# A change to a kernel

A Trainium2 kernel in raw Bass. Each change is traced through the code before it is run; then its result is given, and at the end why.

## The inputs

From the reference program:

~~~python
D_MODEL = 1024
BATCH = 1
SEQ = 256
DEPTH = 2
CHUNK = 64
EPS = 1e-6
NEG_INF = -1e30
HEAD_DIM = 64
N_Q_HEADS = 8
N_KV_HEADS = 2
Q_WIDTH = N_Q_HEADS * HEAD_DIM
KV_WIDTH = N_KV_HEADS * HEAD_DIM
WINDOW = 128
WINDOW_CHUNKS = WINDOW // CHUNK
ROPE_THETA = 500000.0
ROT_DIM = HEAD_DIM // 4
LRU_WIDTH = D_MODEL // 2
LRU_BLOCKS = 8
LRU_BLOCK = LRU_WIDTH // LRU_BLOCKS
CONV_WIDTH = 4
LRU_C = 8.0
IN_SPLITS = (Q_WIDTH, Q_WIDTH + KV_WIDTH, Q_WIDTH + 2 * KV_WIDTH, Q_WIDTH + 2 * KV_WIDTH + LRU_WIDTH)
IN_WIDTH = Q_WIDTH + 2 * KV_WIDTH + 2 * LRU_WIDTH
MIX_WIDTH = Q_WIDTH + LRU_WIDTH
SSM_GROUP = 16
SSM_GROUPS = D_MODEL // SSM_GROUP
SSM_STATE = 64
DT_MIN = 0.001
DT_MAX = 0.1
N_GROUPS = 4
EXPERTS_PER_GROUP = 4
N_EXPERTS = N_GROUPS * EXPERTS_PER_GROUP
TOP_K = 2
D_FF_EXPERT = 512
N_AB = (DEPTH + 1) // 2
N_C = DEPTH // 2
kernel_name = "hybrid_swa_rglru_s5_hmoe_block"
~~~

The reference program's inputs, by name, type and shape:

~~~text
x: float32 [1, 256, 1024]
c: float32 [1, 1024]
positions: int32 [1, 256]
ada_w: float32 [2, 1024, 6144]
ada_b: float32 [2, 6144]
norm_mix_g: float32 [2, 1024]
norm_ffn_g: float32 [2, 1024]
ab_w_in: float32 [1, 1024, 1792]
ab_sinks: float32 [1, 8]
ab_conv_w: float32 [1, 4, 512]
ab_conv_b: float32 [1, 512]
ab_gate_a_w: float32 [1, 8, 64, 64]
ab_gate_a_b: float32 [1, 512]
ab_gate_x_w: float32 [1, 8, 64, 64]
ab_gate_x_b: float32 [1, 512]
ab_lambda: float32 [1, 512]
ab_w_out: float32 [1, 1024, 1024]
s5_a_re: float32 [1, 64, 64]
s5_a_im: float32 [1, 64, 64]
s5_log_dt: float32 [1, 64]
s5_b_re: float32 [1, 64, 64, 16]
s5_b_im: float32 [1, 64, 64, 16]
s5_c_re: float32 [1, 64, 16, 64]
s5_c_im: float32 [1, 64, 16, 64]
s5_d: float32 [1, 64, 16]
s5_glu_w: float32 [1, 1024, 2048]
s5_glu_b: float32 [1, 2048]
moe_wg: float32 [2, 1024, 4]
moe_bg: float32 [2, 4]
moe_we: float32 [2, 1024, 4, 4]
moe_be: float32 [2, 4, 4]
moe_w1: float32 [2, 16, 1024, 512]
moe_w3: float32 [2, 16, 1024, 512]
moe_w2: float32 [2, 16, 512, 1024]
final_g: float32 [1024]
~~~

## The kernel

This version passes the check below. Parts that the changes do not touch are left out, as marked.

~~~python
from contextlib import ExitStack
import concourse.bass as bass
from concourse import mybir
F32 = mybir.dt.float32
I32 = mybir.dt.int32
ALU = mybir.AluOpType
ACT = mybir.ActivationFunctionType
AX = mybir.AxisListType
P = 128
D = 1024
T = 256
NB = T // P
KD = D // P
HALF = 512
# ... lines 15 to 26 left out
KF = FF // P
# ... lines 28 to 30 left out
STATE, CH = 64, 16
NQT = 32
# ... lines 33 to 48 left out
AT = {key: n for n, key in enumerate(ORDER)}
# ... lines 50 to 63 left out
WORK = 14848
class Chain:
    def __init__(self, eng, sem):
        self.eng, self.sem, self.n, self.off = eng, sem, 0, 0
    def link(self, ins):
        ins.then_inc(self.sem, 1)
        self.n += 1
        self.eng.wait_ge(self.sem, self.off + self.n)
    def enter(self, i, per):
        self.off, self.start, self.per = i * per, self.n, per
    def leave(self, turns):
        assert self.n - self.start == self.per, (self.n - self.start, self.per)
        self.n, self.off = self.start + self.per * turns, 0
def build(nc, a, out):
    ctx = ExitStack()
    with ctx:
        def sb(name, shape, dt=F32):
            return ctx.enter_context(nc.sbuf_tensor(name, shape, dt))
        sems = {}
        def S(name):
            if name not in sems:
                sems[name] = ctx.enter_context(nc.semaphore(name))
            return sems[name]
        ring = sb("ring", [P, SLOTS, SLOT])
        x = sb("x", [P, NB, D])
        xhat = sb("xhat", [P, NB, D])
        hT = sb("hT", [P, KD, T])
        yg = sb("yg", [P, NG, D])
        grow = sb("grow", [P, D])
        ident = sb("ident", [P, P])
        ones = sb("ones", [P, P])
        before = sb("before", [P, P])
        slot_no = sb("slot_no", [P, P])
        cols = sb("cols", [P, N_ROWS])
        mod = sb("mod", [P, 2, 6, KD])
        modA = sb("modA", [P, 4, KD])
        adab = sb("adab", [P, 2, 6 * KD])
        stat = sb("stat", [P, 8])
        condc = sb("condc", [P, KD])
        wr_f = sb("wr_f", [P, 2 * KD * NR + 12])
        wr_sb = wr_f[:, 0:2 * KD * NR].rearrange("p (l k n) -> p l k n", l=2, k=KD)
        rb = sb("rb", [P, 2, NR])
        rt = sb("rt", [P, 320])
        rti = sb("rti", [P, 2 + NG], I32)
        slotv = sb("slotv", [P, P])[:, :]
        condz = sb("condz", [P, KD, 64])
        sel = sb("sel", [P, 32])[:, :]
        s5c = sb("s5c", [P, 9, NQT])
        work = sb("work", [P, WORK])
        PS = ctx.enter_context(nc.psum_tensor("PS", [P, 8, HALF], F32))
        bank = [PS[:, i, :] for i in range(8)]
        def w3(off, *dims):
            n = 1
            for d in dims:
                n *= d
            v = work[:, off:off + n]
            if len(dims) == 1:
                return v
            names = " ".join("abcd"[:len(dims)])
            return v.rearrange(f"p ({names}) -> p {names}", **dict(zip("abcd", dims)))
        aslot = w3(0, KD, HALF)
        arow0 = w3(KD * HALF, HALF)
        W0 = KD * HALF + HALF
        T0 = WORK - 4 * 2 * KD * P - KD * P
        rows = yg[0:N_ROWS, 0, 0:P]
        crow = yg[0:KD, 0, P:2 * P]
        brow = yg[0:6 * KD, 1, 0:2 * P].rearrange("r (l p) -> r l p", l=2)
        o = W0
        qkv = w3(o, NB, 768); o += NB * 768
        qT = w3(o, 4, T); o += 4 * T
        kT = w3(o, NKV, T); o += NKV * T
        xr = w3(o, LT, T); o += LT * T
        xc = w3(o, LT, T); o += LT * T
        gate = w3(o, LT, T); o += LT * T
        gaw = w3(o, 2, LT, P); o += 2 * LT * P
        rope = w3(o, 8, NB * RH); o += 8 * NB * RH
        rq = w3(o, 4, 10 * RH); o += 4 * 10 * RH
        smx = w3(o, 5, NB * NQ); o += 5 * NB * NQ
# ... lines 142 to 147 stand in the diff
        PT = yg[:, 3, :].rearrange("p (s n) -> p s n", n=HALF)
        P1 = xhat[:, :, :].rearrange("p b n -> p (b n)").rearrange("p (h n) -> p h n", n=T)
        k2 = xhat[:, 0, 0:HALF].rearrange("p (b n) -> p b n", b=NB)
        lr_t, lr_u = xr, qT
        o = 0
        pick = w3(o, NB, EPG, P); o += NB * EPG * P
        pickW = w3(o, NB, EPG, P); o += NB * EPG * P
        he = w3(o, 2, HALF); o += 2 * HALF
# ... lines 156 to 165 stand in the diff
        hg_hi = yg[:, 2:4, :].rearrange("p a (k n) -> p (a k) n", n=HALF)
        hg = [hg_lo[:, k, :] if k < 4 else hg_hi[:, k - 4, :] for k in range(KD)]
        pickT = grow[:, :].rearrange("p (e t) -> p e t", t=T)
        acc = [bank[4 + m] for m in range(4)]
        strips = pickW[:, :, :, :].rearrange("p b e n -> p (b e n)")[:, 0:T]
        krow = rt[:, 248:248 + 9 * (NG + 1)].rearrange("p (g n) -> p g n", n=9)
        kcur = rt[:, 293:302]
        most = rt[:, 302:306]
        worst = rt[:, 306:308]
        warm = rt[:, 319:320]
        by_bge = lambda ap: ap.rearrange("p (b g e) -> p b g e", b=NB, g=NG)
        sets10 = lambda ap: ap.rearrange("p (s e) -> p s e", e=EPG)
        sets_b = lambda ap: ap.rearrange("p (b s e) -> p b s e", b=NB, e=EPG)
        lg, less, oh1 = rt[:, 0:40], rt[:, 40:80], rt[:, 100:140]
        lane = rt[:, 0:40]
        mx1, key1 = rt[:, 80:90], rt[:, 90:100]
        second = rt[:, 140:172]
        member = rt[:, 140:172]
        mx2, oh2 = rt[:, 172:180], rt[:, 180:212]
        prio = rt[:, 212:216]
        exp_g, exp_2 = rt[:, 216:224], rt[:, 224:232]
        gsum, e2nd, wt1, wt2 = (rt[:, o_:o_ + NB] for o_ in (232, 234, 236, 238))
        gt = rt[:, 240:248].rearrange("p (b e) -> p b e", b=NB)
        o = T0
        G1 = w3(o, 2, KD, P); o += 2 * KD * P
        G0 = w3(o, 2, KD, P); o += 2 * KD * P
# ... lines 192 to 206 stand in the diff
        pr = [[prods[:, m, :] for m in range(4)],
              [prods[:, 4, :], prods[:, 5, :], yg[:, 0, 0:HALF], yg[:, 0, HALF:D]]]
        q_a = w3(o, 4, HALF); o += 4 * HALF
        diagD = w3(o, 2, P); o += 2 * P
        assert o <= T0, o
        qq = [q_a, xhat[:, :, :].rearrange("p b (h n) -> p (b h) n", n=HALF)]
        rot = ring[:, 4:6, :].rearrange("p s (k v n) -> p (s k) v n", v=2, n=HALF)
        rot_d = nc.dram_tensor("rot_tables", [P, KD, 2, HALF], F32).ap()
        actT = yg[:, 2:4, :].rearrange("p a (k t) -> p (a k) t", t=T)
        glub = yg[0:4, 1, HALF:D]
        arow1 = yg[:, 1, 0:HALF]
        fing = hT[:, 0:4, :].rearrange("p k t -> p (k t)")
        TABLES = ((2, 0, 0, 0), (2, 0, 1, 5), (2, 1, 0, 2), (2, 1, 1, 3),
                  (1, 0, 0, 0), (1, 1, 0, 1), (0, 0, 0, 2), (0, 1, 0, 0),
                  (1, 0, 1, 4), (1, 1, 1, 5), (0, 0, 1, 7), (0, 1, 1, 4))
        K0_BANK = (3, 6)
        GLU_PAIRS = ((0, 0), (0, 1), (1, 0), (1, 1))
        GLU_BANK = ((6, 5), (0, 1), (7, 4), (2, 3))
        BATCHES = ((0, ADA_FIRST), (ADA_FIRST, ADA_EARLY), (ADA_EARLY, ADA_ALL))
        arows = (arow0, arow0, arow1)
        def halves(tab):
            return [tab[u * 64:u * 64 + 64].rearrange("p k (q g c) -> p (k q) g c", g=2, c=CH)[:, :, u, :]
                    for u in range(2)]
        def col(name, k):
            at, n = ROWS[name]
            return cols[:, at + k:at + k + 1]
        def unit_dst(n):
            return ring[:, n % SLOTS, :]
        def ada_unit(u):
            if ADA_SLOT[u] == "a":
                return aslot
            return u3(ADA_SLOT[u])
        ada_turn = lambda u: 16 * (ADA_SLOT[:u].count(ADA_SLOT[u]) + 1)
        def loaded(eng, n, i=None):
            v = 16 * (n // SLOTS + 1)
            if n >= MOE_BASE[1] and (n - ADA_BASE) % SLOTS < 2:
                v -= 16
            eng.wait_ge(S(f"loaded{n % SLOTS}"), v if i is None else v + i * (16 * PER_GROUP // SLOTS))
        def u3(n, c=HALF):
            return ring[:, n % SLOTS, :].rearrange("p (k c) -> p k c", c=c)
        ada_v = a["ada_w"].rearrange("l (k p) n -> l p k n", p=P)
        w1_v = a["moe_w1"].rearrange("l e (k p) f -> l p e k f", p=P)
        w3_v = a["moe_w3"].rearrange("l e (k p) f -> l p e k f", p=P)
        w2_v = a["moe_w2"].rearrange("l e (k p) n -> l p e k n", p=P)
        moe_v = {"w1": w1_v, "w3": w3_v, "w2": w2_v}
        MAXG = NG - 1
        def moe_src(L, w, e):
            return moe_v[w][L, :, e, :, :]
        block = ctx.enter_context(nc.Block())
        @block.sync
        def _(sp_):
            reader = {0: ("q_ps", 2), 1: ("xr_ps", 1), 2: ("gate_ps", 1), 3: ("gate_ps", 2), 4: ("m_ps", 3),
                      5: ("m_ps", 4)}
            reader.update({ADA_BASE + j: ("ada_used", ADA_ALL - 1 + j) for j in range(2)})
            reader.update({GLU_BASE + j: ("glu_ps", 4 * (j // 2) + 3 + j % 2) for j in range(N_GLU)})
            signal = {"w1": "a_ps", "w3": "b_ps", "w2": "y_ps"}
            def free_slot(n):
                m = n - SLOTS
                if m < 0:
                    return
                if m in reader:
                    sp_.wait_ge(S(reader[m][0]), reader[m][1])
                else:
                    L = int(m >= MOE_BASE[1])
                    w, e = ORDER[(m - MOE_BASE[L]) % PER_GROUP]
                    sp_.wait_ge(S(signal[w]), 16 * L + EPG * ((m - MOE_BASE[L]) // PER_GROUP) + e + 1)
            def send(n, src, c, width):
                free_slot(n)
                sp_.dma_start(u3(n, c)[:, :, 0:width], src).then_inc(S(f"loaded{n % SLOTS}"), 16)
            def send_expert(L, j, group):
                w, e = ORDER[j]
                sp_.dma_start(u3(MOE_BASE[L] + j, D if w == "w2" else FF), moe_src(L, w, group * EPG + e)).then_inc(
                    S(f"loaded{(MOE_BASE[L] + j) % SLOTS}"), 16)
            def send_ada(u):
                earlier = [m for m in range(u) if ADA_SLOT[m] == ADA_SLOT[u]]
                if earlier:
                    sp_.wait_ge(S("ada_used"), earlier[-1] + 1)
                c0 = u % A_UNITS * HALF
                sp_.dma_start(ada_unit(u), ada_v[u // A_UNITS, :, :, c0:c0 + HALF]).then_inc(
                    S(f"ada_slot_{ADA_SLOT[u]}"), 16)
            win = a["ab_w_in"][0].rearrange("(k p) n -> p k n", p=P)
            for u in range(ADA_FIRST):
                send_ada(u)
            for j in range(N_WIN):
                w = min(HALF, IN_W - j * HALF)
                if j == 3:
                    send_ada(4)
                    sp_.wait_ge(S("ada_used"), 3)
                send(j, win[:, :, j * HALF:j * HALF + w], HALF, w)
            wout = a["ab_w_out"][0].rearrange("(k p) n -> p k n", p=P)
            slot_free = {7: ("q_ps", 2), 8: ("xr_ps", 1), 10: ("gate_ps", 1), 11: ("gate_ps", 2)}
            for u in range(5, ADA_EARLY):
                if u == 9:
                    for j in range(N_WOUT):
                        sp_.wait_ge(S("ada_used"), 5 + j)
                        send(N_WIN + j, wout[:, :, j * HALF:(j + 1) * HALF], HALF, HALF)
                if u in slot_free:
                    sp_.wait_ge(S(slot_free[u][0]), slot_free[u][1])
                send_ada(u)
            sp_.wait_ge(S("pv_done"), 6)
            for v, name in enumerate(("s5_c_re", "s5_c_im")):
                for u in range(2):
                    sp_.dma_start(Cn[:, v, :, u * 64:(u + 1) * 64],
                                  a[name][0].rearrange("(k g) c p -> (g c) k p", k=KD)).then_inc(S("cn_in"), 16)
            for L in range(2):
                n0 = MOE_BASE[L]
                for j in ((3, 0, 1, 2, 4, 5), range(SLOTS))[L]:
                    free_slot(n0 + j)
                    if L == 0 and j < 4:
                        sp_.wait_ge(S("ada_used"), (14, 15, 16, 12)[j])
                    send_expert(L, j, 0)
                with sp_.Fori(0, NG - 1) as i:
                    for half in range(2):
                        for j in range(SLOTS):
                            w, e = ORDER[j + (0 if half == 0 else SLOTS)]
                            sp_.wait_ge(S(signal[w]), 16 * L + e + 1 + i * EPG)
                            send_expert(L, j + (SLOTS if half == 0 else 0), i + half)
                for j in range(SLOTS, PER_GROUP):
                    free_slot(n0 + (NG - 1) * PER_GROUP + j)
                    send_expert(L, j, NG - 1)
                sp_.wait_ge(S("over_known"), L + 1)
                n_over = sp_.value_load(rti[0:1, 0:1], min_val=0, max_val=T)
                grp = sp_.value_load(rti[0:1, 1:2], min_val=0, max_val=MAXG)
                with sp_.If(n_over > 0):
                    with sp_.Fori(0, EPG // 2) as ee:
                        for j in range(SLOTS):
                            w = ("w1", "w3", "w2")[j % 3]
                            sp_.wait_ge(S(f"over_used{L}"), ee * SLOTS + (j + 1))
                            cw = D if w == "w2" else FF
                            sp_.dma_start(u3(j, cw), moe_src(L, w, grp * EPG + ee * 2 + j // 3)).then_inc(
                                S(f"over_in{L}_{j}"), 16)
                    sp_.wait_ge(S(f"over_used{L}"), SLOTS + 3 * EPG)
# ... lines 339 to 345 stand in the diff
                        send_ada(u)
                        if u == ADA_EARLY + 1:
                            for jj, q in enumerate((0, 2)):
                                send(GLU_BASE + jj, glu[:, :, q * HALF:(q + 1) * HALF], HALF, HALF)
                    for jj, q in ((2, 1), (3, 3)):
                        sp_.wait_ge(S("q_ready"), KD // 2 if jj == 2 else KD)
                        send(GLU_BASE + jj, glu[:, :, q * HALF:(q + 1) * HALF], HALF, HALF)
            for b in range(NB):
                sp_.wait_ge(S("out_ready"), b + 1)
                sp_.dma_start(out[0, b * P:(b + 1) * P, :], xhat[:, b, :]).then_inc(S("out_stored"), 16)
            sp_.wait_ge(S("out_stored"), 16 * NB)
        @block.gpsimd
        def _(pool):
            g = nc.gpsimd
            ch = Chain(pool, S("pool_order"))
            g.memset(wr_f[:, 2 * KD * NR:], 0.0)
            ch.link(g.memset(condz[:, :, :], 0.0))
            ch.link(g.memset(ident[:, :], 0.0))
            g.affine_select(out=ident[:, :], in_=ident[:, :], compare_op=ALU.not_equal, fill=1.0, base=0,
                            pattern=[[-1, P]], channel_multiplier=1).then_inc(S("ident_ready"), 1)
            ch.link(g.memset(ones[:, :], 1.0))
            ch.link(g.affine_select(out=before[:, :], in_=ones[:, :], compare_op=ALU.is_gt, fill=0.0, base=0,
                                    pattern=[[1, P]], channel_multiplier=-1))
            g.iota(slot_no[:, :], pattern=[[1, P]], base=0, channel_multiplier=0,
                   allow_small_or_imprecise_dtypes=True).then_inc(S("consts_ready"), 1)
            g.iota(slotv[:, :], pattern=[[1, P]], base=0, channel_multiplier=0,
                   allow_small_or_imprecise_dtypes=True).then_inc(S("consts_ready"), 1)
            pool.wait_ge(S("consts_ready"), 2)
            pool.dma_start(rti[:, 0:NB], a["positions"][0].rearrange("(b p) -> p b", p=P),
                           allow_slow_non_contiguous=True).then_inc(S("pos_in"), 16)
            s5_rows = a["s5_a_re"][0].rearrange("(q g) p -> q (g p)", g=2)
            pool.dma_start(s5i[0:NQT, 0, :], s5_rows).then_inc(S("s5_in"), 16)
            pool.dma_start(s5i[0:NQT, 1, :], a["s5_a_im"][0].rearrange("(q g) p -> q (g p)", g=2)).then_inc(
                S("s5_in"), 16)
            pool.dma_start(s5i[0:NQT, 2, 0:2], a["s5_log_dt"][0].rearrange("(q g) -> q g", g=2)).then_inc(
                S("s5_in"), 16)
            ch.link(g.memset(gaw[:, :, :, :], 0.0))
            pool.wait_ge(S("ada_used"), ADA_FIRST)
            for v, name in enumerate(("ab_gate_a_w", "ab_gate_x_w")):
                src = a[name][0].rearrange("(k b) d e -> b d k e", b=2)
                for b in range(2):
                    pool.dma_start(gaw[b * 64:(b + 1) * 64, v, :, b * 64:(b + 1) * 64], src[b]).then_inc(
                        S("gaw_in"), 16)
            pool.dma_start(sink[:, :], a["ab_sinks"].to_broadcast([P, NQ])).then_inc(S("small_in"), 16)
            for L in range(2):
                pool.dma_start(wr_sb[:, L, :, 0:NG], a["moe_wg"][L].rearrange("(k p) g -> p k g", p=P)).then_inc(
                    S("small_in"), 16)
                pool.dma_start(wr_sb[:, L, :, NG:], a["moe_we"][L].rearrange("(k p) g e -> p k (g e)", p=P)).then_inc(
                    S("small_in"), 16)
# ... lines 395 to 401 stand in the diff
            pool.wait_ge(S("lru_ready"), 1)
            pool.wait_ge(S("pv_done"), 6)
            g.memset(H1[:, :, :, :], 0.0).then_inc(S("h1_zero"), 1)
            g.memset(K0[:, :, :], 0.0)
# ... lines 406 to 412 stand in the diff
                pool.wait_ge(S("narrow_known"), L + 1)
                key = krow[:, 0:NG, 0:8].rearrange("p g (b e) -> p b g e", b=NB)
                mine = less[:, 0:32].rearrange("p (b g e) -> p b g e", b=NB, g=NG)
                pair = lane[:, 0:16].rearrange("p (b g e) -> p b g e", b=NB, g=2)
                above, excess = lane[:, 16:20], lane[:, 20:24]
                g.tensor_scalar(above, most, P + 0.5, None, ALU.is_gt)
                g.tensor_scalar(excess, most, -float(P), None, ALU.add)
                ch.link(g.tensor_scalar(mine, key, 1000.0, None, ALU.add))
                g.tensor_tensor(excess, excess, above, ALU.mult)
                g.tensor_tensor(above, above, slot_no[:, 0:NG], ALU.mult)
                ch.link(g.tensor_tensor(mine, mine, by_bge(member), ALU.mult))
                g.tensor_tensor(excess[:, 0:2], excess[:, 0:2], excess[:, 2:4], ALU.add)
                g.tensor_tensor(above[:, 0:2], above[:, 0:2], above[:, 2:4], ALU.add)
                ch.link(g.tensor_tensor(pair, mine[:, :, 0:2, :], mine[:, :, 2:4, :], ALU.add))
                g.tensor_tensor(worst[:, 0:1], excess[:, 0:1], excess[:, 1:2], ALU.add)
                g.tensor_tensor(worst[:, 1:2], above[:, 0:1], above[:, 1:2], ALU.add)
                last_row = krow[:, NG, 0:8].rearrange("p (b e) -> p b e", b=NB)
                ch.link(g.tensor_tensor(last_row, pair[:, :, 0, :], pair[:, :, 1, :], ALU.add))
                g.memset(krow[:, NG, 8:9], 0.0)
                g.tensor_scalar(last_row, last_row, -1000.0 - P, None, ALU.add)
                g.tensor_copy(rti[:, 0:2], worst).then_inc(S("over_known"), 1)
            over_row(0)
            for tab, c0 in ((G1, 3), (G0, 5)):
                for w, (s1, s2, op) in enumerate(((0, 1, ALU.subtract), (1, 0, ALU.add))):
                    g.tensor_tensor(bt1[:, :, :], Bl[:, s1, :, :], cb(c0), ALU.mult)
                    ch.link(g.tensor_tensor(bt2[:, :, :], Bl[:, s2, :, :], cb(c0 + 1), ALU.mult))
                    for u, dst in enumerate(halves(tab[:, w])):
# ... lines 440 to 484 stand in the diff
            ct = [ca_t[:, m, :].rearrange("p (q c) -> p q c", c=32) for m in range(2)]
            for hf in range(2):
                g.tensor_tensor(ct[0], q32(H1[:, 0], hf), ab(7, hf), ALU.mult)
                ch.link(g.tensor_tensor(ct[1], q32(H1[:, 1], hf), ab(8, hf), ALU.mult))
                ch.link(g.tensor_tensor(q32(H0[:, 0], hf), ct[0], ct[1], ALU.add))
                g.tensor_tensor(ct[0], q32(H1[:, 0], hf), ab(8, hf), ALU.mult)
                ch.link(g.tensor_tensor(ct[1], q32(H1[:, 1], hf), ab(7, hf), ALU.mult))
                ch.link(g.tensor_tensor(q32(H0[:, 1], hf), ct[1], ct[0], ALU.subtract))
            pool.sem_inc(S("h0_ready"), 1)
            for k in range(1, KD):
                p_ = pr[k % 2]
                pool.wait_ge(S("s_used"), k + 1)
                pool.wait_ge(S("q_ready"), k)
                g.tensor_tensor(p_[0], p_[0], p_[1], ALU.add)
                g.tensor_tensor(p_[2], p_[2], p_[3], ALU.subtract).then_inc(S("sum_ready"), 1)
            over_row(1)
        @block.scalar
        def _(act):
            s = nc.scalar
            for name in ('heT_ready', 'y_act', 'sil_ready'):
                act.sem_inc(S(name), PRIMED[name])
            ch = Chain(act, S("act_order"))
            act.dma_start(crow, a["c"][0].rearrange("(k p) -> k p", p=P)).then_inc(S("c_in"), 16)
            act.dma_start(x[:, :, :], a["x"][0].rearrange("(b p) n -> p b n", p=P)).then_inc(S("x_in"), 16)
            names = {"mix0": a["norm_mix_g"][0:1], "ffn0": a["norm_ffn_g"][0:1],
                     "mix1": a["norm_mix_g"][1:2], "ffn1": a["norm_ffn_g"][1:2],
                     "conv_b": a["ab_conv_b"], "ga_b": a["ab_gate_a_b"], "gx_b": a["ab_gate_x_b"],
                     "lam": a["ab_lambda"]}
            for name, (at, n) in ROWS.items():
                dst = rows[at:at + n, :]
                if name == "s5d":
                    src = a["s5_d"][0].rearrange("(k g) c -> k (g c)", k=KD)
                elif name == "conv_w":
                    src = a["ab_conv_w"][0].rearrange("j (k p) -> (j k) p", p=P)
                else:
                    src = names[name][0].rearrange("(k p) -> k p", p=P)
                act.dma_start(dst, src).then_inc(S("rows_in"), 16)
            for L in range(2):
                act.dma_start(brow[:, L, :], a["ada_b"][L].rearrange("(r p) -> r p", p=P)).then_inc(S("rows_in"), 16)
            act.wait_ge(S("c_ps"), 1)
            ch.link(s.activation(condc[:, :], bank[2][:, 0:KD], ACT.Silu))
            act.wait_ge(S("pool_order"), 1)
            s.activation(condz[:, :, 32], condc[:, :], ACT.Copy).then_inc(S("cond_ready"), 1)
            def norm(n):
                if n == 0:
                    act.wait_ge(S("x_in"), 16)
                else:
                    act.wait_ge(S("x_new"), n)
                s.activation(xhat[:, 0, :], x[:, 0, :], ACT.Square, accum_out=stat[:, 0:1]).then_inc(S("ss_act"), 1)
                act.wait_ge(S("var_ready"), n + 1)
                s.activation(stat[:, 4:6], stat[:, 2:4], ACT.Sqrt).then_inc(S("std_ready"), 1)
            def modulate(n):
                L, sec = n // 2, (SH_M if n % 2 == 0 else SH_F)
                act.wait_ge(S("modA_ready"), n + 1)
                for k in (0, 1, 4, 5):
                    act.wait_ge(S("xT_ps"), 4 * n + k // 2 + 1)
                    s.activation(hT[:, k, :], bank[k // 2][:, (k % 2) * T:(k % 2 + 1) * T], ACT.Identity, scale=modA[:, n, k:k + 1],
# ... lines 542 to 547 stand in the diff
            norm(0)
            act.wait_ge(S("c_ps"), 2)
            ch.link(s.activation(cols[:, :], bank[4][:, 0:N_ROWS], ACT.Copy))
            s.activation(adab[:, :, :], bank[5][:, 0:12 * KD].rearrange("p (l n) -> p l n", l=2), ACT.Copy).then_inc(
                S("cols_ready"), 1)
            def rows_out(i):
                act.wait_ge(S("ada_used"), BATCHES[i][1])
                s.activation(arows[i], bank[7], ACT.Copy).then_inc(S("ada_rows"), 1)
            rows_out(0)
            R = s5r
            act.wait_ge(S("s5_in"), 16 * 3)
            s.activation(R[0:NQT, 2, 0:2], s5i[0:NQT, 2, 0:2], ACT.Exp).then_inc(S("s5_act"), 1)
            modulate(0)
            act.wait_ge(S("rope_arg"), 1)
            ch.link(s.activation(sp[:, 1, :], sp[:, 0, :], ACT.Exp))
            ch.link(s.activation(sp[:, 1, :], sp[:, 1, :], ACT.Ln, bias=1.0))
            s.activation(sp[:, 1, :], sp[:, 1, :], ACT.Copy).then_inc(S("sp_ln"), 1)
            act.wait_ge(S("rope_arg"), 2)
            s.activation(rope[:, 4:6, :], rope[:, 2:4, :], ACT.Sin).then_inc(S("rope_ready"), 1)
            act.wait_ge(S("s5_th"), 1)
            s.activation(R[0:NQT, 8:10, :], R[0:NQT, 10:12, :], ACT.Sin)
            s.activation(R[0:NQT, 7, :], R[0:NQT, 5, :], ACT.Exp).then_inc(S("s5_act"), 1)
            for b in range(NB):
                act.wait_ge(S("q_ps"), b + 1)
                s.activation(qkv[:, b, 0:HALF], bank[4 + b], ACT.Copy).then_inc(S("q_evac"), 1)
            act.wait_ge(S("q_ps"), 3)
            s.activation(qT[:, :, :], PS[:, 4:6, :].rearrange("p b (j t) -> p (b j) t", j=2), ACT.Copy).then_inc(
                S("qT_ready"), 1)
            act.wait_ge(S("xr_ps"), 1)
            s.activation(xr[:, 0:2, :], bank[0].rearrange("p (j t) -> p j t", j=2), ACT.Copy).then_inc(S("xr_ready"), 1)
            def exp_scores(b):
                act.wait_ge(S("s_less_m"), b + 1)
                if b == 0:
                    s.activation(P0[0:64, :, 0:64], P0[0:64, :, 0:64], ACT.Exp, scale=SCALE)
                    s.activation(P0[64:P, :, 0:P], P0[64:P, :, 0:P], ACT.Exp, scale=SCALE)
                else:
                    s.activation(P1[0:64, :, 64:192], P1[0:64, :, 64:192], ACT.Exp, scale=SCALE)
                    s.activation(P1[64:P, :, P:T], P1[64:P, :, P:T], ACT.Exp, scale=SCALE)
                s.activation(smx[:, 2, b * NQ:(b + 1) * NQ], smx[:, 1, b * NQ:(b + 1) * NQ], ACT.Exp,
                             scale=SCALE).then_inc(S("p_exp"), 1)
            exp_scores(0)
            act.wait_ge(S("xr_ps"), 2)
            s.activation(xr[:, 2:4, :], bank[1].rearrange("p (j t) -> p j t", j=2), ACT.Copy).then_inc(S("xr_ready"), 1)
            exp_scores(1)
            act.wait_ge(S("gate_ps"), 2)
            s.activation(gate[:, :, :], PS[:, 0:2, :].rearrange("p b (j t) -> p (b j) t", j=2),
                         ACT.Gelu_apprx_tanh).then_inc(S("gate_ready"), 1)
            def pT_evac(f):
                act.wait_ge(S("pT_ps"), f + 1)
                if f >= 2:
                    act.wait_ge(S("pv_done"), f - 1)
                s.activation(PT[:, f % 2, :], bank[6 if f % 2 == 0 else 0], ACT.Copy).then_inc(S("pT_ready"), 1)
            pT_evac(0)
            pT_evac(1)
            act.wait_ge(S("lru_ps"), 1)
            for j in range(LT):
                s.activation(lr_r[:, j, :], PS[:, 2 + j // 2, (j % 2) * T:(j % 2 + 1) * T], ACT.Sigmoid,
                             bias=col("ga_b", j))
            for j in range(LT):
                last = s.activation(lr_i[:, j, :], PS[:, 4 + j // 2, (j % 2) * T:(j % 2 + 1) * T], ACT.Sigmoid,
                                    bias=col("gx_b", j))
            last.then_inc(S("lru_ri"), 1)
            for f in range(2, 6):
                pT_evac(f)
            act.wait_ge(S("pv_done"), 2)
            s.activation(mixT[:, 0:4, 0:P], bank[1].rearrange("p (i t) -> p i t", i=4), ACT.Copy)
# ... lines 614 to 627 left out
            def table_evac(lo, hi):
                for n_ in range(lo, hi):
                    act.wait_ge(S("tab_ps"), n_ + 1)
                    src, w, hf, at = TABLES[n_]
                    blk = bank[at]
                    if n_ < 4:
                        act.wait_ge(S("h1_zero"), 1)
                        for u in range(2):
                            pr_ = slice(u * 64, u * 64 + 64)
                            dst = H1[pr_, w, hf * 4:hf * 4 + 4, :].rearrange("p k (q g c) -> p (k q) g c", g=2, c=CH)[:, :, u, :]
                            src = blk[pr_, :].rearrange("p (k g c) -> p k g c", g=2, c=CH)[:, :, u, :]
# ... lines 639 to 740 left out
            for m, (h, b) in enumerate(GLU_PAIRS):
# ... lines 742 to 748 left out
            act.dma_start(fing, a["final_g"].rearrange("(o n) -> o n", o=1).to_broadcast([P, D])).then_inc(S("fg_in"), 16)
            norm(4)
        @block.vector
        def _(dve):
# ... lines 753 to 755 left out
            ch = Chain(dve, S("dve_order"))
            link = ch.link
# ... lines 758 to 826 left out
            q = slice(0, NQT)
            dve.wait_ge(S("s5_in"), 16 * 3)
            dve.wait_ge(S("s5_act"), 1)
            dtb = R[q, 2, 0:2].unsqueeze(2).to_broadcast([NQT, 2, STATE])
# ... lines 831 to 857 left out
            link(tt(0, row(0), row(1), ALU.subtract))
# ... lines 859 to 864 left out
            tt(5, row(15), row(2), ALU.subtract)
# ... lines 866 to 870 left out
            for b in range(NB):
                hd = qkv[:, b, 0:640].rearrange("p (h n) -> p h n", n=HEAD)
                x1, x2 = hd[:, :, 0:RH], hd[:, :, RH:ROT]
                cc = rope[:, 4, b * RH:(b + 1) * RH].unsqueeze(1).to_broadcast([P, 10, RH])
                ss = rope[:, 5, b * RH:(b + 1) * RH].unsqueeze(1).to_broadcast([P, 10, RH])
# ... lines 876 to 880 left out
                v.tensor_tensor(x1, t[0], t[1], ALU.subtract)
                link(v.tensor_tensor(x2, t[2], t[3], ALU.add))
                kh = qkv[:, b, NQ * HEAD:640].rearrange("p (g n) -> p g n", g=NKV)
                v.tensor_copy(k2[:, b, :].rearrange("p (g u n) -> p g u n", g=NKV, u=2),
                              kh.unsqueeze(2).to_broadcast([P, NKV, 2, HEAD])).then_inc(S("rope_done"), 1)
                dve.wait_ge(S("rope_done"), b + 1)
            dve.wait_ge(S("s5_cols_ps"), 1)
            v.tensor_copy(s5c[:, :, :], bank[3][:, 0:9 * NQT].rearrange("p (r q) -> p r q", r=9)).then_inc(
                S("s5c_ready"), 1)
# ... lines 890 to 897 left out
            for b in range(NB):
# ... lines 899 to 914 left out
                v.tensor_tensor(smx[:, 1, b * NQ:(b + 1) * NQ], sk, mx, ALU.subtract)
                for lo, hi, k0, k1 in rng:
                    for r in range(2):
                        m = smx[lo:hi, 0, b * NQ + 4 * r:b * NQ + 4 * r + 4].unsqueeze(2).to_broadcast(
                            [64, 4, k1 - k0])
                        last = v.tensor_tensor(pp[lo:hi, 4 * r:4 * r + 4, k0:k1], sc[r][lo:hi, :, k0:k1], m,
                                               ALU.subtract)
# ... lines 922 to 934 left out
            for b in range(NB):
# ... lines 936 to 942 left out
                v.tensor_tensor(pp[:, :, 0:n_k], pp[:, :, 0:n_k], den.unsqueeze(2).to_broadcast([P, NQ, n_k]),
# ... lines 944 to 958 left out
            def residual(n, waits, psum):
                dve.wait_ge(S("grow_ready"), n + 1)
                tmp = xhat[:, 0, :].rearrange("p (h n) -> p h n", h=2)
                for b in range(NB):
                    for h in range(2):
                        dve.wait_ge(S(waits), (2 * b + h + 1) + 4 * (n // 2))
                        gr = grow[:, h * HALF:(h + 1) * HALF]
# ... lines 966 to 971 left out
            def ffn(L):
# ... lines 973 to 980 left out
                over = lambda ap, n_: ap.unsqueeze(2).to_broadcast([P, n_, EPG])
                r8 = lambda ap: ap.rearrange("p (b e) -> p b e", b=NB)
                prio_b = lambda n_: prio.unsqueeze(1).to_broadcast([P, n_, EPG])
                dve.wait_ge(S("router_ps"), L + 1)
                link(v.tensor_tensor(lg.rearrange("p (b n) -> p b n", b=NB), bank[7][:, 0:2 * NR].rearrange(
                    "p (b n) -> p b n", b=NB), rb[:, L:L + 1, :].to_broadcast([P, NB, NR]), ALU.add))
                link(v.tensor_reduce(mx1, sets10(lg), AX.X, ALU.max))
                v.tensor_tensor(sets10(less), sets10(lg), over(mx1, 10), ALU.subtract).then_inc(S("lg_ready"), 1)
# ... lines 989 to 1004 left out
                v.tensor_tensor(by_bge(member), by_bge(member), group.unsqueeze(3).to_broadcast([P, NB, NG, EPG]),
# ... lines 1006 to 1016 left out
                v.tensor_tensor(by_bge(lane8), first, wt1.unsqueeze(2).unsqueeze(3).to_broadcast([P, NB, NG, EPG]),
                                ALU.mult)
                link(v.tensor_tensor(by_bge(oh2), by_bge(oh2), wt2.unsqueeze(2).unsqueeze(3).to_broadcast(
                    [P, NB, NG, EPG]), ALU.mult))
                link(v.tensor_tensor(oh2, oh2, lane8, ALU.add))
                link(v.tensor_tensor(by_bge(oh2), by_bge(oh2), group.unsqueeze(3).to_broadcast([P, NB, NG, EPG]),
# ... lines 1023 to 1049 left out
                with dve.Fori(0, NG) as i:
                    ch.enter(i, 2)
# ... lines 1052 to 1078 left out
                ch.leave(NG)
# ... lines 1080 to 1120 left out
            def scans(k):
                for w in range(2):
                    for q4 in range(4):
                        r_ = s5c[:, 0, 4 * k + q4:4 * k + q4 + 1].to_broadcast([P, NJ])
# ... lines 1125 to 1141 left out
            link(v.tensor_tensor(pr[0][2], pr[0][2], pr[0][3], ALU.subtract))
# ... lines 1143 to 1153 left out
            for m, (h, b) in enumerate(GLU_PAIRS):
# ... lines 1155 to 1157 left out
                link(v.tensor_tensor(q_a[:, m, :], q_a[:, m, :], grow[:, h * HALF:(h + 1) * HALF], ALU.mult))
# ... lines 1159 to 1168 left out
        def _(pe):
# ... lines 1170 to 1173 left out
            def bcol(ap, n=P):
                return ap.to_broadcast([ap.shape[0], n])
# ... lines 1176 to 1252 left out
            for m, r in enumerate((4, 8, 9, 10, 11, 5, 6, 12, 13)):
                last = tr(bank[3][:, m * NQT:(m + 1) * NQT], s5r[0:NQT, r, :], NQT)
# ... lines 1255 to 1261 left out
            def xr_tile(j):
# ... lines 1263 to 1265 left out
                if j % 2:
                    last.then_inc(S("xr_ps"), 1)
# ... lines 1268 to 1306 left out
            pe.wait_ge(S("s5c_ready"), 1)
# ... lines 1308 to 1325 left out
            def turn_p(f):
# ... lines 1327 to 1333 left out
                for m, (hh, kb) in enumerate(part):
                    last = tr(bank[6 if f % 2 == 0 else 0][:, m * P:(m + 1) * P], pp[:, hh, kb * P:(kb + 1) * P])
                last.then_inc(S("pT_ps"), 1)
            def weigh(f):
# ... lines 1338 to 1341 left out
                for m, (hh, kb) in enumerate(part):
# ... lines 1343 to 1374 left out
            def turn_tables(lo, hi):
                for n_ in range(lo, hi):
                    src, w, hf, at = TABLES[n_]
                    if n_ == 0:
                        pe.wait_ge(S("cn_in"), 64)
                    if n_ == 2:
                        pe.wait_ge(S("grow_ready"), 2)
                    if n_ == 7:
                        pe.wait_ge(S("tab_evac"), 5)
                    if n_ == 11:
# ... lines 1385 to 1404 left out
            def product_down(w, narrow, left=heT, to=2):
                steps = [(h, c4) for h in range(2) for c4 in range(KF)]
                if narrow:
                    steps = [(h, c4) for c4 in range(KF) for h in range(2)]
                for h, c4 in steps:
# ... lines 1410 to 1610 left out
            def states(k):
# ... lines 1612 to 1615 left out
                for w in range(2):
                    for l, tab in enumerate((G0, G1)):
# ... lines 1618 to 1709 left out
~~~

## The check

Each version is built for the chip and then run in the instruction-level simulator with its race detector on. The run must end, and the outputs must be finite and agree with the reference within bounds. A version can fail by a data race, a semaphore race, a deadlock, NaN or inf, wrong values, a read of memory that it has not written, or a refusal by the build. The simulator fills memory that was never written with NaN and refuses most reads of bytes that still belong to an earlier tile.

## Change 1, to the kernel above

~~~diff
--- before.py
+++ after.py
@@ -142,6 +142,13 @@
         sink = w3(o, NQ); o += NQ
         sp = w3(o, 4, LT); o += 4 * LT
         assert o <= WORK - 2 * KD * P, o
+        E2 = w3(o, 2, NQT, 16); o += 2 * NQT * 16
+        E1 = w3(o, 2, NQT, 8); o += 2 * NQT * 8
+        Ew = w3(o, 5, NQT); o += 5 * NQT
+        rtmp = w3(o, HALF); o += HALF
+        assert o <= WORK, o
+        Et = grow[:, 0:HALF].rearrange("p (m n) -> p m n", m=2)
+        rot_st = [grow[:, 0:HALF], grow[:, HALF:]]
         mixT = yg[:, 0:2, :].rearrange("p a (k t) -> p (a k) t", t=T)
         lr_r, lr_i = hT[:, 0:LT, :], hT[:, LT:2 * LT, :]
         P0 = yg[:, 2, :].rearrange("p (h n) -> p h n", n=P)
@@ -156,10 +163,9 @@
         heT = w3(o, HALF); o += HALF
         heT3 = he[:, 0, :]
         gfrow = w3(o, D); o += D
-        Et = w3(o, 2, NQT * 8)
         ca_t = w3(o, 2, HALF)
-        stage = w3(o, HALF); o += HALF
-        rtmp = w3(o, HALF); o += HALF
+        bt1 = w3(o, NQT, CH); o += HALF
+        bt2 = w3(o, NQT, CH); o += HALF
         assert o <= T0, o
         MTMP = 0
         hg_lo = hT[:, :, :].rearrange("p k t -> p (k t)").rearrange("p (k n) -> p k n", n=HALF)
@@ -192,15 +198,10 @@
         H1 = w3(o, 2, KD, P); o += 2 * KD * P
         K0 = w3(o, KD, P); o += KD * P
         H0 = w3(o, 2, KD, P)
-        E2 = w3(o, 2, NQT, 16)
-        E1 = w3(o + 2 * NQT * 16, 2, NQT, 8)
-        Ew = w3(o + 3 * NQT * 16, 5, NQT)
         Bl = w3(o, 2, NQT, CH)
         s5i = w3(o + 2 * NQT * CH, 3, P); o += 2 * KD * P
         assert o == WORK
         s5r = yg[:, 2:4, :].rearrange("p a (r n) -> p (a r) n", n=P)
-        bt1 = stage.rearrange("p (q c) -> p q c", c=CH)
-        bt2 = rtmp.rearrange("p (q c) -> p q c", c=CH)
         Cn = yg[:, 2:4, :].rearrange("p v (k n) -> p v k n", n=P)
         o = 0
         prods = w3(o, 6, HALF); o += 6 * HALF
@@ -339,7 +340,8 @@
                 if L == 0:
                     glu = a["s5_glu_w"][0].rearrange("(k p) n -> p k n", p=P)
                     sp_.wait_ge(S("y_ps"), 16)
-                    sp_.wait_ge(S("rot_out"), 32 * KD)
+                    for v in range(2):
+                        sp_.wait_ge(S(f"rot_out{v}"), 16 * KD)
                     for h in range(2):
                         sp_.dma_start(rot[:, 4 * h:4 * h + 4], rot_d[:, 4 * h:4 * h + 4]).then_inc(S(f"rot_in{h}"), 16)
                     for u in range(ADA_EARLY, ADA_ALL):
@@ -395,7 +397,46 @@
                 pool.dma_start(rb[:, L, 0:NG], a["moe_bg"][L:L + 1].to_broadcast([P, NG])).then_inc(S("small_in"), 16)
                 pool.dma_start(rb[:, L, NG:], a["moe_be"][L:L + 1].rearrange("l g e -> l (g e)").to_broadcast(
                     [P, NG * EPG])).then_inc(S("small_in"), 16)
-            pool.wait_ge(S("xr_ps"), 2)
+            pool.wait_ge(S("s5c_ready"), 1)
+            w32 = lambda m: Ew[:, m, :]
+            g.tensor_tensor(w32(2), s5c[:, 1, :], s5c[:, 1, :], ALU.mult)
+            g.tensor_tensor(w32(3), s5c[:, 2, :], s5c[:, 2, :], ALU.mult)
+            ch.link(g.tensor_tensor(w32(4), s5c[:, 1, :], s5c[:, 2, :], ALU.mult))
+            g.tensor_tensor(w32(0), w32(2), w32(3), ALU.subtract)
+            ch.link(g.tensor_scalar(w32(1), w32(4), 2.0, None, ALU.mult))
+            for table, steps in ((E2, (1, 2, 4, 8)), (E1, (1, 2, 4))):
+                Ec, Es = table[:, 0, :, :], table[:, 1, :, :]
+                g.memset(Ec[:, :, 0:1], 1.0)
+                ch.link(g.memset(Es[:, :, 0:1], 0.0))
+                for n_ in steps:
+                    c_b = w32(0).unsqueeze(2).to_broadcast([P, NQT, n_])
+                    s_b = w32(1).unsqueeze(2).to_broadcast([P, NQT, n_])
+                    te = [Et[:, m, 0:NQT * n_].rearrange("p (q n) -> p q n", n=n_) for m in range(2)]
+                    g.tensor_tensor(te[0], Ec[:, :, 0:n_], c_b, ALU.mult)
+                    ch.link(g.tensor_tensor(te[1], Es[:, :, 0:n_], s_b, ALU.mult))
+                    ch.link(g.tensor_tensor(Ec[:, :, n_:2 * n_], te[0], te[1], ALU.subtract))
+                    g.tensor_tensor(te[0], Ec[:, :, 0:n_], s_b, ALU.mult)
+                    ch.link(g.tensor_tensor(te[1], Es[:, :, 0:n_], c_b, ALU.mult))
+                    ch.link(g.tensor_tensor(Es[:, :, n_:2 * n_], te[0], te[1], ALU.add))
+                    g.tensor_tensor(w32(2), w32(0), w32(0), ALU.mult)
+                    g.tensor_tensor(w32(3), w32(1), w32(1), ALU.mult)
+                    ch.link(g.tensor_tensor(w32(4), w32(0), w32(1), ALU.mult))
+                    g.tensor_tensor(w32(0), w32(2), w32(3), ALU.subtract)
+                    ch.link(g.tensor_scalar(w32(1), w32(4), 2.0, None, ALU.mult))
+            for k in range(KD):
+                outer = lambda e: e[:, 4 * k:4 * k + 4, :].unsqueeze(3).to_broadcast([P, 4, 8, 16])
+                inner = lambda e: e[:, 4 * k:4 * k + 4, :].unsqueeze(2).to_broadcast([P, 4, 8, 16])
+                t4 = lambda v: v.rearrange("p (q a j) -> p q a j", q=4, a=8)
+                e1c, e1s, e2c, e2s = E1[:, 0], E1[:, 1], E2[:, 0], E2[:, 1]
+                for v, (p1, p2, p3, p4, op) in enumerate(((e1c, e2c, e1s, e2s, ALU.subtract),
+                                                          (e1s, e2c, e1c, e2s, ALU.add))):
+                    stage = rot_st[v]
+                    if k:
+                        pool.wait_ge(S(f"rot_out{v}"), 16 * k)
+                    g.tensor_tensor(t4(stage), outer(p1), inner(p2), ALU.mult)
+                    ch.link(g.tensor_tensor(t4(rtmp), outer(p3), inner(p4), ALU.mult))
+                    ch.link(g.tensor_tensor(stage, stage, rtmp, op))
+                    pool.dma_start(rot_d[:, k, v, :], stage).then_inc(S(f"rot_out{v}"), 16)
             for v, name in enumerate(("s5_b_re", "s5_b_im")):
                 pool.dma_start(Bl[:, v, :, :], a[name][0].rearrange("(q g) p c -> (g p) q c", g=2)).then_inc(
                     S("bl_in"), 16)
@@ -406,7 +447,6 @@
             g.memset(G1[:, :, :, :], 0.0)
             ch.link(g.memset(G0[:, :, :, :], 0.0))
             pool.wait_ge(S("bl_in"), 32)
-            pool.wait_ge(S("s5c_ready"), 1)
             pool.wait_ge(S("ada_used"), ADA_EARLY)
             cb = lambda r: s5c[:, r, :].unsqueeze(2).to_broadcast([P, NQT, CH])
             def over_row(L):
@@ -440,45 +480,6 @@
                         pr_ = slice(u * 64, u * 64 + 64)
                         ch.link(g.tensor_tensor(dst, bt1[pr_, :, :], bt2[pr_, :, :], op))
             pool.sem_inc(S("b_tables"), 1)
-            w32 = lambda m: Ew[:, m, :]
-            g.tensor_tensor(w32(2), s5c[:, 1, :], s5c[:, 1, :], ALU.mult)
-            g.tensor_tensor(w32(3), s5c[:, 2, :], s5c[:, 2, :], ALU.mult)
-            ch.link(g.tensor_tensor(w32(4), s5c[:, 1, :], s5c[:, 2, :], ALU.mult))
-            g.tensor_tensor(w32(0), w32(2), w32(3), ALU.subtract)
-            ch.link(g.tensor_scalar(w32(1), w32(4), 2.0, None, ALU.mult))
-            for table, steps in ((E2, (1, 2, 4, 8)), (E1, (1, 2, 4))):
-                Ec, Es = table[:, 0, :, :], table[:, 1, :, :]
-                g.memset(Ec[:, :, 0:1], 1.0)
-                ch.link(g.memset(Es[:, :, 0:1], 0.0))
-                for n_ in steps:
-                    c_b = w32(0).unsqueeze(2).to_broadcast([P, NQT, n_])
-                    s_b = w32(1).unsqueeze(2).to_broadcast([P, NQT, n_])
-                    te = [Et[:, m, 0:NQT * n_].rearrange("p (q n) -> p q n", n=n_) for m in range(2)]
-                    g.tensor_tensor(te[0], Ec[:, :, 0:n_], c_b, ALU.mult)
-                    ch.link(g.tensor_tensor(te[1], Es[:, :, 0:n_], s_b, ALU.mult))
-                    ch.link(g.tensor_tensor(Ec[:, :, n_:2 * n_], te[0], te[1], ALU.subtract))
-                    g.tensor_tensor(te[0], Ec[:, :, 0:n_], s_b, ALU.mult)
-                    ch.link(g.tensor_tensor(te[1], Es[:, :, 0:n_], c_b, ALU.mult))
-                    ch.link(g.tensor_tensor(Es[:, :, n_:2 * n_], te[0], te[1], ALU.add))
-                    g.tensor_tensor(w32(2), w32(0), w32(0), ALU.mult)
-                    g.tensor_tensor(w32(3), w32(1), w32(1), ALU.mult)
-                    ch.link(g.tensor_tensor(w32(4), w32(0), w32(1), ALU.mult))
-                    g.tensor_tensor(w32(0), w32(2), w32(3), ALU.subtract)
-                    ch.link(g.tensor_scalar(w32(1), w32(4), 2.0, None, ALU.mult))
-            for k in range(KD):
-                outer = lambda e: e[:, 4 * k:4 * k + 4, :].unsqueeze(3).to_broadcast([P, 4, 8, 16])
-                inner = lambda e: e[:, 4 * k:4 * k + 4, :].unsqueeze(2).to_broadcast([P, 4, 8, 16])
-                t4 = lambda v: v.rearrange("p (q a j) -> p q a j", q=4, a=8)
-                e1c, e1s, e2c, e2s = E1[:, 0], E1[:, 1], E2[:, 0], E2[:, 1]
-                for v, (p1, p2, p3, p4, op) in enumerate(((e1c, e2c, e1s, e2s, ALU.subtract),
-                                                          (e1s, e2c, e1c, e2s, ALU.add))):
-                    if k or v:
-                        pool.wait_ge(S("rot_out"), 16 * (2 * k + v))
-                    g.tensor_tensor(t4(stage), outer(p1), inner(p2), ALU.mult)
-                    ch.link(g.tensor_tensor(t4(rtmp), outer(p3), inner(p4), ALU.mult))
-                    ch.link(g.tensor_tensor(stage, stage, rtmp, op))
-                    pool.dma_start(rot_d[:, k, v, :], stage).then_inc(S("rot_out"), 16)
-            pool.wait_ge(S("rot_out"), 32 * KD)
             pool.wait_ge(S("tab_evac"), 4)
             q32 = lambda t, hf: t.rearrange("p k (q c) -> p (k q) c", c=32)[:, 16 * hf:16 * hf + 16, :]
             ab = lambda r, hf: s5c[:, r, 16 * hf:16 * hf + 16].unsqueeze(2).to_broadcast([P, 16, 32])
@@ -542,6 +543,9 @@
                                  bias=mod[:, L, sec, k:k + 1]).then_inc(S("hT_act"), 1)
             def gate_row(n):
                 act.wait_ge(S("grow_ps"), n + 1)
+                if n == 0:
+                    for v in range(2):
+                        act.wait_ge(S(f"rot_out{v}"), 16 * KD)
                 at, row = 4 if n == 0 else 2, grow if n % 2 == 0 else gfrow
                 s.activation(row[:, 0:HALF], bank[at], ACT.Copy)
                 s.activation(row[:, HALF:], bank[at + 1], ACT.Copy).then_inc(S("grow_ready"), 1)
~~~

### Trace

1. The hunks, in order.
- Layout, phase one: `E2`, `E1`, `Ew`, `rtmp` are placed in `work` after `sp`. `Et` and the pair `rot_st` become views of `grow`.
- Layout, MoE phase: `Et` and `stage` go. `bt1`, `bt2` are placed directly, beside `ca_t`.
- Layout at `H0`: the old `E2`, `E1`, `Ew` and the old `bt1`, `bt2` views go.
- SP: one wait on `rot_out` at `32 * KD` becomes two, on `rot_out0` and `rot_out1`, at `16 * KD`.
- Pool, early: `xr_ps >= 2` is replaced by `s5c_ready >= 1`, followed by the whole rotation-table block.
- Pool: the later `s5c_ready` wait goes.
- Pool, late: the old rotation block and its final `rot_out` wait go.
- Activation: `gate_row(0)` gains waits on both `rot_out{v}`.

2. Space, in floats. W0 = 4096 + 512 = 4608. `qkv` ends at 6144, `qT` 7168, `kT` 7680, `xr` 8704, `xc` 9728, `gate` 10752, `gaw` 11776, `rope` (RH = 8) 11904, `rq` 12224, `smx` 12304, `sink` 12312, `sp` 12328. The old assert needs 12800, so it holds. Then `E2` is 12328–13352, `E1` 13352–13864, `Ew` 13864–14024, `rtmp` 14024–14536. `WORK` is 14848, so 312 floats (1248 bytes) remain. MoE layout: 1024 + 1024 + 1024 + 512 + 1024 = 4608, then `bt1` to 5120 and `bt2` to 5632. T0 = 14848 − 8192 − 1024 = 5632, so `assert o <= T0` holds exactly. `ca_t` covers 4608–5632, as the old stage and rtmp did.

3. What the new ranges overlap. T0 = 5632: `G1` to 7680, `G0` to 9728, `H1` to 11776, `K0` to 12800, `H0` 12800–14848. `Bl` is 12800–13824 and `s5i` 13824–14208. So `E2` lies on the top of `K0` and on `Bl`; `E1` on `Bl` and 40 floats of `s5i`; `Ew` and `rtmp` on `s5i`. Each pair needs an order.

4. Does Pool overwrite `s5i` while it is still being read? The printed readers are Activation's Exp of `s5i[0:NQT, 2, 0:2]`, which signals `s5_act`, and the vector block after `dve.wait_ge(S("s5_act"), 1)`. That block produces `s5r`; PE transposes `s5r` rows into bank 3 and `dve.wait_ge(S("s5_cols_ps"), 1)` precedes the copy with `s5c_ready`. Both `s5i` readers therefore precede the signal by data. Pool's first write to `Ew` follows `pool.wait_ge(S("s5c_ready"), 1)`. The three load DMAs were waited for at 48. Some of the vector lines are left out, but every s5 quantity feeds those columns, so the wait covers the overlap.

5. Does the `Bl` DMA land on `E1`/`E2` still in use? It is issued after the k loop. The last table readers are the two multiplies of k = 7, v = 1; the second is linked, and the add that follows is linked also. The Trainium skill says Pool cores do not hold back for each other, yet each core takes its own instructions in order, so completion of the later linked one on all eight cores covers the unlinked one before it. The DMA is issued after that wait. The stage DMAs still in flight read `grow`, not `Bl`.

6. `K0` memset over 12328–12800: it sits on Pool after `lru_ready` and `pv_done`, and after the same links. `H1` stops at 11776. `H0` is written much later. No conflict.

7. What did `xr_ps >= 2` protect? `Bl` formerly began at 12800, beyond all of phase one, so no live bytes were behind it. The memsets of `H1`, `K0`, `G1`, `G0` have `lru_ready` and `pv_done >= 6` of their own. Nothing printed loses its order.

8. Table values. The block has the same arithmetic as before. `Et` is [P, 2, 256]; the largest slice is 32 × 8 = 256, for E2 at step 8. Reading `s5c` rows 1 and 2 follows `s5c_ready`. `E2` grows 1, 2, 4, 8 to 16 columns and `E1` to 8; after four doublings of the angle, `Ew` holds 16 times the angle, as E1 needs. Every byte is written before its read. All operands are SBUF float32 on Pool, and none is PSUM.

9. The staging loop. k = 0, v = 0: `grow[:, 0:HALF]` is written over `Et`, whose last readers were linked. k = 0, v = 1: the other half, no wait needed. `rtmp` is rewritten only after the link on the previous add. k = 1, v = 0 waits `rot_out0 >= 16`, the completion of k = 0, v = 0. k = 7 waits 112. Per semaphore only one DMA is in flight, since the next is issued after the full count; two buffers with two semaphores avoid the mixing of completions that the Trainium skill warns of. SP's `16 * KD` = 128 is the full total of eight DMAs on each, so `rot_d` is complete before it is read.

10. Who else touches `grow` at that time? `gate_row(0)` writes it, and now waits both semaphores at 128, so all DMA reads have ended; Pool's own reads precede the DMAs by links. Later even rows of `gate_row` follow on the same engine. `pickT` and the residual reads belong after `grow_ready`. The other printed early scratch views are of `xhat`, `yg`, `hT` and `work`. An early use of `grow` in left-out vector or Activation lines cannot be ruled out, but none is shown.

11. Does the new Activation wait close a cycle? It needs Pool's loop, which needs `s5c_ready`, which needs the vector engine after rope, hence `q_evac`, `rope_ready` and the second `s5_act`. On Activation these come in printed lines before `exp_scores`; no printed call of `gate_row` stands among them, up to the `mixT` evacuation after `pv_done`. `s5c_ready` precedes the vector score work that feeds `p_exp`, so it has been given by then. Pool's earlier waits (`consts_ready`, `ada_used` at ADA_FIRST) do not depend on `gate_row`. The `gaw`, `sink` and router DMAs are issued before the new wait. No cycle.

12. Removed waits late on Pool. `rot_out >= 32 * KD` guarded the reuse of `stage` as `ca_t`. The staging is now `grow`, so on Pool `ca_t` only meets `bt1`/`bt2`, whose reads end in linked instructions before `b_tables`. The removed second `s5c_ready` is covered by the earlier one on the same queue.

13. Weighing: no printed line gives a fault. The riskiest new access is staging in `grow`, closed against its next writer by `act.wait_ge(S(f"rot_out{v}"), 16 * KD)`; the next is `Ew` over `s5i`, closed by `pool.wait_ge(S("s5c_ready"), 1)`. The remaining doubt is a hidden early use of `grow`. The forecast is that the version passes.

Verdict before the run: it passes the check (chance of passing: 84 in 100).

### Result

The version passed the check. It also gave the right result on a Trainium2 chip.

## Why change 1 passed

A near version failed with a semaphore race:

~~~text
SemaphoreRace: Pool (I-679) waits for semaphore $131 rot_out >= 16, which can be met by Pool (I-671) (incremented it to 16) and also by Pool (I-677) (incremented it to 32): on hardware the wait may pass after either.
~~~

From that version to this one:

~~~diff
--- before.py
+++ after.py
@@ -341,5 +341,6 @@
                     glu = a["s5_glu_w"][0].rearrange("(k p) n -> p k n", p=P)
                     sp_.wait_ge(S("y_ps"), 16)
-                    sp_.wait_ge(S("rot_out"), 32 * KD)
+                    for v in range(2):
+                        sp_.wait_ge(S(f"rot_out{v}"), 16 * KD)
                     for h in range(2):
                         sp_.dma_start(rot[:, 4 * h:4 * h + 4], rot_d[:, 4 * h:4 * h + 4]).then_inc(S(f"rot_in{h}"), 16)
@@ -432,9 +433,9 @@
                     stage = rot_st[v]
                     if k:
-                        pool.wait_ge(S("rot_out"), 16 * (2 * k + v - 1))
+                        pool.wait_ge(S(f"rot_out{v}"), 16 * k)
                     g.tensor_tensor(t4(stage), outer(p1), inner(p2), ALU.mult)
                     ch.link(g.tensor_tensor(t4(rtmp), outer(p3), inner(p4), ALU.mult))
                     ch.link(g.tensor_tensor(stage, stage, rtmp, op))
-                    pool.dma_start(rot_d[:, k, v, :], stage).then_inc(S("rot_out"), 16)
+                    pool.dma_start(rot_d[:, k, v, :], stage).then_inc(S(f"rot_out{v}"), 16)
             for v, name in enumerate(("s5_b_re", "s5_b_im")):
                 pool.dma_start(Bl[:, v, :, :], a[name][0].rearrange("(q g) p c -> (g p) q c", g=2)).then_inc(
@@ -544,5 +545,6 @@
                 act.wait_ge(S("grow_ps"), n + 1)
                 if n == 0:
-                    act.wait_ge(S("rot_out"), 32 * KD)
+                    for v in range(2):
+                        act.wait_ge(S(f"rot_out{v}"), 16 * KD)
                 at, row = 4 if n == 0 else 2, grow if n % 2 == 0 else gfrow
                 s.activation(row[:, 0:HALF], bank[at], ACT.Copy)
~~~

The riskiest point is reuse of the two staging halves of `grow`. Pool starts a new product in `rot_st[v]` while the DMA from the other half may still be in flight. What keeps it right is `pool.wait_ge(S(f"rot_out{v}"), 16 * k)`, paired with `.then_inc(S(f"rot_out{v}"), 16)`. On each semaphore the next DMA is issued only after the previous one's full count, so exactly one set of increments can meet each wait: 16 at k = 1, 112 at k = 7.

The near version had the same two halves but one `rot_out`, with the wait `16 * (2 * k + v - 1)`. At k = 1, v = 0 that is 16, while the k = 0, v = 1 DMA had already been issued. The message says the wait for 16 can be met by I-671 (to 16) and also by I-677 (to 32); counted from zero in steps of 16, these are the two k = 0 DMAs. The rule comes from the message, and the Trainium skill's DMA page gives the cause: a DMA's 16 increments come from engines that finish independently, so two DMAs sharing a semaphore can fill each other's count. Pool could then overwrite a half still being read.

The kernel before the change also had one `rot_out`. There a single `stage` and the wait `16 * (2 * k + v)` allowed only one DMA in flight.

The final waiters, SP as reader of `rot_d` and `gate_row(0)` as next writer of `grow`, wait for 128 on each semaphore.

The trace in hindsight. The forecast was right. Step 9 decided it: "Per semaphore only one DMA is in flight" is exactly what the near version lacked, and its values 16, 112 and 128 recount correctly. Step 13 ranked the handover of `grow` to Activation above this, though step 9 had closed the nearer risk.

Steps 4, 10 and 11 rested partly on left-out lines: the vector readers of `s5i`, any early use of `grow`, and where `gate_row(0)` is called. The pass settles these for the simulator's checks: no race, no deadlock and no wrong value came of them. The chip run separately gave the right result.

To carry over. When a change gives a DMA loop a second staging buffer, check that each buffer has its own completion semaphore, or that on the shared one every increment that a wait for a partial total does not count is ordered after that wait or after the increments it counts.
